# A change to a kernel

A Trainium2 kernel in raw Bass. Each change is traced through the code before it is run; then its result is given, and at the end why.

## The inputs

From the reference program:

~~~python
D_MODEL = 1024
BATCH = 1
SEQ = 512
DEPTH = 1
GDN_HEADS = 8
GDN_HEAD_DIM = 128
GDN_WIDTH = GDN_HEADS * GDN_HEAD_DIM
GDN_CHUNK = 64
CONV_K = 5
DIL_GROUPS = ((128, 1), (512, 4), (2048, 16))
DIL_N_GROUPS = 3
DIL_HEADS_PER_GROUP = 4
DIL_HEADS = DIL_N_GROUPS * DIL_HEADS_PER_GROUP
DIL_HEAD_DIM = 128
DIL_WIDTH = DIL_HEADS * DIL_HEAD_DIM
DIL_OUT_WIDTH = DIL_HEADS_PER_GROUP * DIL_HEAD_DIM
DIL_BLOCK = 64
REL_BUCKETS = 32
REL_MAX_DIST = 1024
D_FF = 4 * D_MODEL
EPS = 1e-6
NEG = -1e30
C_QA = 0
C_KA = C_QA + GDN_WIDTH
C_VA = C_KA + GDN_WIDTH
C_ZA = C_VA + GDN_WIDTH
C_AF = C_ZA + GDN_WIDTH
C_AB = C_AF + GDN_HEADS
C_BF = C_AB + GDN_HEADS
C_BB = C_BF + GDN_HEADS
C_QB = C_BB + GDN_HEADS
C_KB = C_QB + DIL_WIDTH
C_VB = C_KB + DIL_WIDTH
C_GA = C_VB + DIL_WIDTH
C_GB = C_GA + D_MODEL
IN_COLS = C_GB + D_MODEL
GRID_W = 64
HEAD_DIM = 64
RWKV_HEADS = 8
RWKV_WIDTH = RWKV_HEADS * HEAD_DIM
DECAY_RANK = 64
ICLR_RANK = 64
GATE_RANK = 128
NA_HEADS = 8
N_GROUPS = 4
def setup_inputs(seed=0):
    out = dict(first_inputs(seed))
    for name, value in second_inputs(seed + 1).items():
        if name != "x":
            out[name + "_2"] = value
    return out
def setup_inputs(seed=0):
    import zlib
    import numpy as np
    out = dict(_drawn_inputs(seed))
    spreads = {}
    factors = {'norm1_g_2': 5.305,
     'w_up_f_2': 3.574,
     'w_up_b_2': 3.596,
     'k_a_2': 2.777,
     'lnx_g_2': 64.0,
     'lnx_b_2': 64.0,
     'q_gain_2': 25.886,
     'k_gain_2': 27.119,
     'rpb_2': 31.662,
     'b_gate_2': 25.955,
     'norm2_g_2': 11.932,
     'b_router_group_2': 64.0,
     'b_router_expert_2': 28.2,
     'k_k_2': 7.341}
    for name, (base, spread) in spreads.items():
        noise = np.random.default_rng([zlib.crc32(name.encode()), seed]).standard_normal(out[name].shape)
        drawn = base * np.exp(spread * noise) if base else spread * noise
        out[name] = __import__('jax').numpy.asarray(drawn.astype(out[name].dtype))
    for name, factor in factors.items():
        out[name] = (out[name] * factor).astype(out[name].dtype)
    return out
~~~

## The kernel

This version passes the check below. Parts that the changes do not touch are left out, as marked.

~~~python
import math
from contextlib import ExitStack, contextmanager
from collections import namedtuple
import numpy as np
import concourse.bass as bass
from concourse import mybir
F32 = mybir.dt.float32
F32R = mybir.dt.float32r
ALU = mybir.AluOpType
ACT = mybir.ActivationFunctionType
AX = mybir.AxisListType.X
U32 = mybir.dt.uint32
ds = bass.ds
P = 128
T = 512
NT = T // P
D = 1024
# ... lines 18 to 30 left out
LINES, LINE = 9, 2 * P - 1
# ... lines 32 to 35 left out
NAROW, NAR = 64, 8
NEXP, NGRP, DE = 32, 4, 256
# ... lines 38 to 105 left out
    def link(self, ins):
        self.n += 1
        ins.then_inc(self.sem, 1)
        self.eng.wait_ge(self.sem, self.n)
# ... lines 110 to 113 left out
class Phase:
# ... lines 115 to 127 left out
    def sb(self, name, shape, dt=F32):
        return self.ctx.enter_context(self.nc.sbuf_tensor(f"{self.name}_{name}", shape, dt))
    def banks(self, n=8):
        return [self.ctx.enter_context(self.nc.psum_tensor(f"{self.name}_bank{i}", [P, 512], F32)) for i in range(n)]
# ... lines 132 to 140 left out
def norm_phase(nc, G, name, gain, first=None, gains=None, parts=None, early=()):
    with Phase(nc, name, "gain_in const_in set_ x_ready xsq xroot h_ready turned parted early_in chain") as ph:
# ... lines 143 to 148 left out
        bank = ph.banks()
        block = ph.block()
        done = 1 if gains is not None else 0
        own = lnw[:, 1 if gains is not None else 0]
# ... lines 153 to 168 left out
        def _(act):
            def squares(t):
                if first is not None:
                    act.wait_ge(x_in[t], 16)
                elif t >= 2:
                    act.wait_ge(s.x_ready, t - 1)
                act.activation(h[:, t, :], G.X[:, t, :], ACT.Square, accum_out=ss[:, 3, t:t + 1]).then_inc(s.xsq, 1)
                act.wait_ge(s.xsq, t + 1 - done)
                if first is not None:
                    act.wait_ge(s.set_, 4)
                act.activation(ss[:, 4, t:t + 1], ss[:, 3, t:t + 1], ACT.Sqrt, bias=G.eps[:, 0:1], scale=1.0 / D).then_inc(s.xroot, 1)
            def take(t):
                for half in range(2):
                    act.wait_ge(s.turned, 2 * t + half + 1)
                    dst = (G.hT[:] if parts is None else parts[0][:])[:, 4 * half:4 * half + 4, t * P:(t + 1) * P]
# ... lines 184 to 248 left out
    for half in range(2):
# ... lines 250 to 253 left out
def attention_phase(nc, G, w_in, rel_bias, hot, band, lines_dram, early):
    W9, CH = 9, 10
    with Phase(nc, "att", "small line_mm lines_ready lines_out toep h_h h_l hi lo proj copied logits logits_taken "
# ... lines 257 to 267 left out
        Y = G.Y[:].rearrange("p t d -> p (t d)")
        wr = Y[:, 0:2 * D].rearrange("p (b k c) -> p b k c", b=2, k=KT)
        PT = Y[:, 2 * D:2 * D + 12 * P].rearrange("p (b c) -> p b c", b=2)
        st = ph.sb("st", [P, SIG, 4])
        bank = ph.banks()
        block = ph.block()
        LW = LINE + 1
# ... lines 275 to 303 left out
        def _(pool):
            for r in range(DHG * W9):
# ... lines 306 to 315 left out
                if 5 <= r < 5 + DHG:
# ... lines 317 to 319 left out
                    src = bass.AP(tensor=lines_dram.tensor, offset=lines_dram.offset + h * LINES * LW,
# ... lines 321 to 323 left out
        def _(pe):
            def chunk(i, c):
# ... lines 326 to 328 left out
                dst = bank[g % 2]
# ... lines 330 to 343 left out
            def logits(a, tail=False):
                i, rho, b = a // SIG, a % SIG, a // SIG % 2
                pe.wait_ge(s.copied, i * CH + (CH if tail else 6))
                if a:
                    pe.wait_ge(s.logits_taken, a - 1 if tail and rho else a)
                b0, b1 = logits_banks(a, tail)
                pe.matmul(b0[:, :], q[b][:, 0, rho, :], k_[b][:, 0, :, :], start=True, stop=True)
                pe.matmul(b1[:, 0:P], q[b][:, 1, rho, :], k_[b][:, 1, rho, :], start=True, stop=True)
                pe.matmul(b1[:, P:2 * P], q[b][:, 2, rho, :], k_[b][:, 2, rho, :], start=True, stop=True).then_inc(s.logits, 1)
            def turn(a):
                pe.wait_ge(s.p_ready, a + 1)
                if a:
                    pe.wait_ge(s.pt_ready, a)
                for j in range(6):
                    ins = pe.transpose(bank[4 + j // 4][:, (j % 4) * P:(j % 4 + 1) * P], L[:, a % SIG, j * P:(j + 1) * P], G.c("ident"))
                ins.then_inc(s.turned, 1)
# ... lines 360 to 398 left out
        def _(act):
# ... lines 400 to 411 left out
            def copy(i, c):
# ... lines 413 to 416 left out
                src = bank[g % 2]
# ... lines 418 to 428 left out
            def turn(a):
                act.wait_ge(s.turned, a + 1)
                if a >= 2:
                    act.wait_ge(s.out, a - 1)
                act.activation(PT[:, a % 2, 0:512], bank[4][:, :], ACT.Copy)
                act.activation(PT[:, a % 2, 512:768], bank[5][:, 0:256], ACT.Copy).then_inc(s.pt_ready, 1)
# ... lines 435 to 519 left out
def products(pe, bank, left, right, pairs, start=True, stop=True):
    for n, (l, r) in enumerate(pairs):
        pe.matmul(bank, left(0, l), right(0, r), start=(start and n == 0), stop=False)
        pe.matmul(bank, left(0, l), right(1, r), start=False, stop=False)
        ins = pe.matmul(bank, left(1, l), right(0, r), start=False, stop=(stop and n == len(pairs) - 1))
# ... lines 525 to 530 left out
def gdn_phase(nc, G, w_in, dt_row, alog_row, convw, norm_col, hh, hl, gc_dram, nt_dram, inv_dram, early, gate_cols, gates_dram, logits_back):
    with Phase(nc, "gdn", "small h_h h_l ab abs_ sc1 sc2 sc3 gd cum cums expd gt turned gts gc_out gcb hi lo proj conv sq vs zs "
# ... lines 533 to 546 left out
        rn = ph.sb("rn", [P, 2, T])
        qT = ph.sb("qT", [P, T])
        kT = ph.sb("kT", [P, 2, T])
# ... lines 550 to 567 left out
        bank = ph.banks()
        block = ph.block()
        xr, yr, hr = (a.rearrange("p a b -> p (a b)") for a in (G.X[:], G.Y[:], G.hT[:]))
        TW = xr.rearrange("p (b m n c) -> p b m n c", b=2, m=4, n=NT)
# ... lines 572 to 580 left out
        raw = [first[0], first[1]] + [wr[:, r % 2] for r in range(2, nblocks)]
# ... lines 582 to 616 left out
        def _(sp):
# ... lines 618 to 627 left out
            def decay_rows(h):
# ... lines 629 to 631 left out
                src = bass.AP(tensor=gc_dram.tensor, offset=gc_dram.offset + h * 16 * P, ap=[[0, P], [1, 16 * P]])
# ... lines 633 to 642 left out
            for p in periods:
# ... lines 644 to 648 left out
                if h is not None:
# ... lines 650 to 652 left out
                    for b in range(NBLK):
                        c0 = slice(b * HB, (b + 1) * HB)
                        src = NTm[c0, h % 2].rearrange("p d n c -> p (d n) c")
# ... lines 656 to 668 left out
                if h is not None:
# ... lines 670 to 679 left out
                    for b in range(NBLK):
                        c0 = slice(b * HB, (b + 1) * HB)
                        dst = TW[c0, h % 2].rearrange("p m n c -> p (m n) c")
# ... lines 683 to 706 left out
        def _(pool):
# ... lines 708 to 712 left out
            def solve(h, between=None):
                pool.wait_ge(s.nt_out, 128 * (h + 1))
                pool.tensor_tensor(NTm[:, h % 2, 0], NTm[:, h % 2, 0], NTm[:, h % 2, 1], ALU.add).then_inc(s.nadd, 1)
                X = XX[:, 0]
# ... lines 717 to 786 left out
        def _(pe):
# ... lines 788 to 792 left out
            def fill(n):
                for _ in range(n):
                    if not todo:
                        return
                    r, k = todo.pop(0)
                    if k == 0:
                        pe.wait_ge(s.lo, r + 1)
                        if r >= 2:
                            pe.wait_ge(*emptied(r - 2))
                    if r == 0:
                        pe.wait_ge(s.h_l, k + 1)
                    ins = products(pe, bank[r % 2][:, :], lambda part, k: ws[:, r % 2, part, k, :], lambda part, k: (hh, hl)[part][:, k, :],
                                   [(k, k)], start=(k == 0), stop=(k == KT - 1))
                    if k == KT - 1:
                        ins.then_inc(s.proj, 1)
# ... lines 808 to 827 left out
            def squares(h):
                pe.wait_ge(s.sq, 2 * h + 1)
                if h == 0:
                    pe.wait_ge(s.gts, 1)
                elif h >= 2:
                    pe.wait_ge(s.r, 6 * (h - 1))
                    pe.wait_ge(s.vn, 8 * (h - 1))
                pe.matmul(bank[4][:, :], G.c("ones"), sq[:, 0, :], start=True, stop=True).then_inc(s.ssq, 1)
                pe.wait_ge(s.sq, 2 * h + 2)
                pe.matmul(bank[5][:, :], G.c("ones"), sq[:, 1, :], start=True, stop=True).then_inc(s.ssq, 1)
# ... lines 838 to 1100 left out
        def _(dve):
# ... lines 1102 to 1132 left out
            def take_yz(i, l):
                A, C, B, N = (TW[:, i % 2, m] for m in (AN, CT, BT, CN))
# ... lines 1135 to 1262 left out
def merge_from_logits(nc, G, name, w_a, w_b, gate_view, w_out, parts, gates_dram, wg, wa, sg, wb_room, out_room, gate_bias=None):
    ka, kb = w_a.shape[0] // P, w_b.shape[0] // P
    last = KT - 1
    with Phase(nc, name, "o_h o_l gate_h first_l second_l gate_in bias_in a_h a_l b_h b_l gate_mm a_mm b_mm sig part mixed next_in") as ph:
# ... lines 1267 to 1274 left out
        bank = ph.banks()
# ... lines 1276 to 1355 left out
        def _(act):
# ... lines 1357 to 1361 left out
            def high_b(q):
# ... lines 1363 to 1365 left out
                act.activation(wbs[:, q % 2, 0], wb[:, q % 2], ACT.Copy).then_inc(s.b_h, 1)
            def split(k):
                act.activation(oh[:, k, :], branch[k], ACT.Copy).then_inc(s.o_h, 1)
# ... lines 1369 to 1385 left out
            act.activation(wgs[:, 0, 0], wg[0], ACT.Copy).then_inc(s.gate_h, 1)
# ... lines 1387 to 1390 left out
            act.activation(wgs[:, 1, 0], wg[1], ACT.Copy).then_inc(s.gate_h, 1)
# ... lines 1392 to 1421 left out
def out_phase(nc, G, name, w_out, rows, gain, ms, out_room, branch_gain=None, parts=None, first_up=None, rows_dram=None, router=None):
    with Phase(nc, name, "w_h w_l m_h m_l done bsq mean broot gain_in x_ready xsq xroot h_ready turned parted up_in up_h up_l "
# ... lines 1424 to 1429 left out
        bank = ph.banks()
# ... lines 1431 to 1472 left out
        def _(pe):
# ... lines 1474 to 1477 left out
            def turn(t):
                pe.wait_ge(s.h_ready, t + 1)
                turn_rows(pe, bank[2 * t:2 * t + 2], h[:, t, :], G.c("ident"), s.turned)
            def route(t):
                if router is not None:
# ... lines 1483 to 1487 left out
                    ins.then_inc(s.logits, 1)
# ... lines 1489 to 1511 left out
        def _(act):
# ... lines 1513 to 1522 left out
            def squares(t):
                act.wait_ge(s.x_ready, t + 1)
                act.activation(h[:, t, :], G.X[:, t, :], ACT.Square, accum_out=ss[:, 3, t:t + 1]).then_inc(s.xsq, 1)
                act.wait_ge(s.xsq, t + 1)
                act.activation(ss[:, 4, t:t + 1], ss[:, 3, t:t + 1], ACT.Sqrt, bias=G.eps[:, 0:1], scale=1.0 / D).then_inc(s.xroot, 1)
            def take(t):
                for half in range(2):
                    act.wait_ge(s.turned, 2 * t + half + 1)
                    dst = (G.hT[:] if parts is None else parts[0][:])[:, 4 * half:4 * half + 4, t * P:(t + 1) * P]
                    act.activation(dst, four(bank[2 * t + half]), ACT.Copy).then_inc(s.parted, 1)
            for k in range(KT):
                act.wait_ge(w_ready[k % 4], 16 * (k // 4) + 16)
                act.activation(ws[:, k, 0], wr[:, out_room[k % 4], :], ACT.Copy).then_inc(s.w_h, 1)
                act.activation(ms[:, k, 0], G.mT[:, k, :], ACT.Copy).then_inc(s.m_h, 1)
# ... lines 1537 to 1544 left out
            else:
# ... lines 1546 to 1553 left out
                act.activation(ms[:, :, 0, 0:DE], first_up[0][:], ACT.Copy).then_inc(s.up_h, 1)
# ... lines 1555 to 1573 left out
        def _(dve):
# ... lines 1575 to 1578 left out
            def residual(t):
                if branch_gain is not None:
# ... lines 1581 to 1583 left out
                    for half in range(2):
                        c0 = slice(half * 512, (half + 1) * 512)
# ... lines 1586 to 1590 left out
                else:
                    dve.wait_ge(x_in[t], 16)
                    for half in range(2):
                        c0 = slice(half * 512, (half + 1) * 512)
# ... lines 1595 to 1602 left out
            def take(t):
                for half in range(2):
                    cols = slice(4 * half, 4 * half + 4), slice(t * P, (t + 1) * P)
                    dve.wait_ge(s.parted, 2 * t + half + 1)
                    dve.tensor_tensor(parts[1][:, cols[0], cols[1]], four(bank[2 * t + half]), parts[0][:, cols[0], cols[1]], ALU.subtract)
            def logits(t):
                if t == 0:
                    dve.wait_ge(s.route_in, 32)
                dve.wait_ge(s.logits, t + 1)
                dve.tensor_tensor(lg[:, t, :], bank[2 * t][:, 0:NGRP + NEXP], brt[:], ALU.add)
# ... lines 1613 to 1615 left out
            if branch_gain is None:
# ... lines 1617 to 1620 left out
                for t in range(2, NT):
                    residual(t)
                    normed(t)
                    if router is not None:
                        logits(t - 2)
                if router is not None:
                    logits(2)
                    logits(3)
# ... lines 1629 to 1645 left out
def ffn_phase(nc, G, groups, view_up, view_down, hh, hl, wu, wus0, gains, gain_rows):
    with Phase(nc, "ff", "up_in down_in up_h up_l down_h down_l up relu square he_h he_l down added gain_in "
# ... lines 1648 to 1653 left out
        bank = ph.banks()
# ... lines 1655 to 1725 left out
        def _(act):
            act.sem_inc(s.relu, 4)
            def high_up(i, j):
# ... lines 1729 to 1732 left out
                act.activation(wus[j][0], wu[:], ACT.Copy).then_inc(s.up_h, 1)
            def high_down(i, j):
# ... lines 1735 to 1737 left out
                act.activation(wds[:, j, 0], wd[:], ACT.Copy).then_inc(s.down_h, 1)
            def units(i, j):
# ... lines 1740 to 1752 left out
                act.activation(hes[:, j, 0], he, ACT.Copy).then_inc(s.he_h, 1)
# ... lines 1754 to 1826 left out
def router_phase(nc, G, lg, rows, expert, place, weight, weights):
    NR, PAD, ROUND = NGRP + NEXP, 16, 8388608.0
    with Phase(nc, "rt", "dif e1 e2 picked counted sel listed chain") as ph:
# ... lines 1830 to 1846 left out
        bank = ph.banks(3)
# ... lines 1848 to 1873 left out
        def _(dve):
# ... lines 1875 to 1910 left out
            for m in range(5):
                src, dst, at = sums[:, m % 2], sums[:, 1 - m % 2], PAD - (1 << m)
                c.link(dve.tensor_tensor(dst[:, PAD:PAD + NEXP], src[:, PAD:PAD + NEXP], src[:, at:at + NEXP], ALU.add))
# ... lines 1914 to 1967 left out
def moe_phase(nc, G, weights, rows, expert, rows_dram, y_dram):
    with Phase(nc, "moe", "turned hg_in act_s hid turned2 heT gu down y0 y1") as ph:
# ... lines 1970 to 1972 left out
        bank = ph.banks()
# ... lines 1974 to 2024 left out
        def _(pe):
            def turn(q):
                j = q % 2
                pe.wait_ge(h_in[j], q // 2 * 16 + 16)
                for half in range(2):
                    if q or half:
                        pe.wait_ge(s.act_s, q * 2 + half - 1)
                    for k in range(4):
                        kk = 4 * half + k
                        ins = pe.transpose(bank[half][:, k * P:(k + 1) * P], hg[:, j].rearrange("p (c k) -> p k c", k=KT)[:, kk], G.c("ident"))
                    ins.then_inc(s.turned, 1)
            def gate_up(q):
# ... lines 2037 to 2044 left out
                for k in range(KT):
                    for e in range(2):
                        half = slice(e * HALF, (e + 1) * HALF)
# ... lines 2048 to 2057 left out
            def down(q):
# ... lines 2059 to 2062 left out
                for half in range(2):
                    if q:
                        pe.wait_ge(s.y0 if half == 0 else s.y1, q)
                    for f in range(2):
                        for e in range(2):
                            r = slice(e * HALF, (e + 1) * HALF)
# ... lines 2069 to 2071 left out
            turn(0)
            gate_up(0)
            turn(1)
            for q in range(PAIRS):
# ... lines 2076 to 2078 left out
                if q + 2 < PAIRS:
                    turn(q + 2)
                down(q)
        @block.scalar
        def _(act):
            def rows_in(q):
                j = q % 2
                for half in range(2):
# ... lines 2087 to 2089 left out
                    act.activation(hgT[:, j, 4 * half:4 * half + 4, :], four(bank[half]), ACT.Copy).then_inc(s.act_s, 1)
# ... lines 2091 to 2096 left out
            def take(q):
# ... lines 2098 to 2101 left out
                act.activation(yo[:, j, 0:512], bank[5][:, :], ACT.Copy).then_inc(s.y0, 1)
# ... lines 2103 to 2171 left out
def grid_attention_phase(nc, G, w_in, rpb, gains, hh, hl, x_dram, early):
    PAIR, UNITS = 4, 8
    with Phase(nc, "na", "toep small hi lo proj copied sqd ssq lnd rn qk vtr vtok masked logits taken negmax expd "
               "p_ready turned pt out out_taken bias_ready spill early_in chain achain") as ph:
        s = ph.s
        w_ready = ph.sems("w_ready", 2)
        toep = ph.sems("toep", PAIR)
        ws = ph.sb("ws", [P, 2, 2, KT, P], F32R)
        bias = ph.sb("bias", [P, 8, 14, 64])
        gn = ph.sb("gn", [P, 2])
# ... lines 2182 to 2191 stand in the diff
        Y = G.Y[:].rearrange("p t d -> p (t d)")
        wr = Y[:, 0:2048].rearrange("p (b k c) -> p b k c", b=2, k=KT)
        L = Y[:, 2048:4096].rearrange("p (r c) -> p r c", r=4)
# ... lines 2195 to 2200 stand in the diff
                if r < 2:
                    sp.sem_inc(w_ready[r], 16)
                elif r < last:
                    sp.wait_ge(s.lo, r - 1)
                    c0 = cols[r % 3] + r // 3 * P
                    sp.dma_start(wr[:, r % 2], wv[:, :, c0:c0 + P]).then_inc(w_ready[r % 2], 16)
            def rows(i):
                for h in (2 * i, 2 * i + 1):
                    for half in range(2):
                        src = bass.AP(tensor=rpb.tensor, offset=rpb.offset + (h * 15 + 1 - half) * 127, ap=[[1, 64], [127, 14], [1, 64]])
                        sp.dma_start(bias[64 * half:64 * half + 64, h], src).then_inc(toep[i], 16)
            load(0)
            load(1)
            sp.dma_start(gn[:], gains).then_inc(s.small, 16)
# ... lines 2215 to 2220 left out
            for dst, view in early:
                sp.dma_start(dst, view).then_inc(s.early_in, 16)
# ... lines 2223 to 2230 left out
        def _(pe):
            todo = []
            def fill(n):
                for _ in range(n):
                    if not todo:
                        return
                    i, b, k = todo.pop(0)
                    r = 3 * i + b
                    if k == 0:
                        pe.wait_ge(s.lo, r + 1)
                        if b == 0 and i:
                            pe.wait_ge(s.vtok, i)
                        elif b == 1 and i:
                            pe.wait_ge(s.lnd, 2 * i)
                        elif b == 2:
                            pe.wait_ge(s.lnd, 2 * i + 1)
                    ins = products(pe, bank[b % 2][:, :], lambda part, k: ws[:, r % 2, part, k, :], lambda part, k: (hh, hl)[part][:, k, :],
                                   [(k, k)], start=(k == 0), stop=(k == KT - 1))
                    if k == KT - 1:
                        ins.then_inc(s.proj, 1)
            def squares(i, n):
                pe.wait_ge(s.sqd, 2 * i + n + 1)
                pe.matmul(bank[n][:, :], G.c("blk64"), sq[:, n, :], start=True, stop=True).then_inc(s.ssq, 1)
            def turn_v(i):
                pe.wait_ge(s.copied, 3 * i + 3)
                for n in range(NT):
                    ins = pe.transpose(bank[0][:, n * P:(n + 1) * P], raw[:, 2, n * P:(n + 1) * P], G.c("ident"))
                ins.then_inc(s.vtr, 1)
# ... lines 2259 to 2270 stand in the diff
                pe.wait_ge(s.p_ready, a + 1)
                if a >= 2:
                    pe.wait_ge(s.pt, a - 1)
                for n in range(NT):
# ... lines 2275 to 2313 stand in the diff
            c = Chain(act, s.achain)
            def higher(r):
                if r < last:
                    act.wait_ge(w_ready[r % 2], 16 * (r // 2) + 16)
                    if r >= 2:
                        act.wait_ge(s.proj, r - 1)
                    act.activation(ws[:, r % 2, 0], wr[:, r % 2], ACT.Copy).then_inc(s.hi, 1)
            def take(i, n):
                act.wait_ge(s.proj, 3 * i + n + 1)
                if n < 2 and i:
                    act.wait_ge(s.qk, 2 * i)
                elif n == 2 and i:
                    act.wait_ge(s.vtr, i)
                act.activation(raw[:, n, :], bank[n % 2][:, :], ACT.Copy).then_inc(s.copied, 1)
                if n < 2:
                    act.wait_ge(s.copied, 3 * i + n + 1)
                    act.activation(sq[:, n, :], raw[:, n, :], ACT.Square).then_inc(s.sqd, 1)
            def root(i, n):
                act.wait_ge(s.ssq, 2 * i + n + 1)
                act.activation(rn[:, n, :], bank[n][:, :], ACT.Ln, bias=G.eps[:, 0:1], scale=1.0 / 64).then_inc(s.lnd, 1)
                act.wait_ge(s.lnd, 2 * i + n + 1)
                act.activation(rn[:, n, :], rn[:, n, :], ACT.Exp, scale=-0.5).then_inc(s.rn, 1)
            def take_v(i):
                act.wait_ge(s.vtr, i + 1)
                if i >= 2:
                    act.wait_ge(s.out, UNITS * (i - 1))
                act.activation(v[:, i % 2], four(bank[0]), ACT.Copy).then_inc(s.vtok, 1)
            def exps(a):
                act.wait_ge(s.negmax, a + 1)
# ... lines 2343 to 2351 stand in the diff
            take(0, 0)
            higher(2)
            take(0, 1)
            higher(3)
            root(0, 0)
            root(0, 1)
            take(0, 2)
# ... lines 2359 to 2361 left out
            for i in range(PAIR):
                more = i + 1 < PAIR
                for m in range(UNITS):
                    a = UNITS * i + m
                    if a + 1 < PAIR * UNITS:
                        exps(a + 1)
                    turn(a)
                    if not more:
# ... lines 2370 to 2380 left out
                    elif m == 5:
                        take(i + 1, 2)
                        higher(3 * i + 7)
                    elif m == 6:
                        take_v(i + 1)
        @block.vector
        def _(dve):
# ... lines 2388 to 2401 stand in the diff
            def column_mask(i):
                dve.wait_ge(toep[i], 16 * 4)
                bf = bias[:, 2 * i:2 * i + 2].rearrange("p h x c -> p (h x) c")
                dve.tensor_tensor(bf, bf, G.c("colmask").unsqueeze(1).to_broadcast([P, 2 * 14, 64]), ALU.add).then_inc(s.masked, 1)
# ... lines 2406 to 2412 stand in the diff
                    dve.wait_ge(s.turned, a - 3)
                dve.wait_ge(s.logits, a + 1)
                dve.tensor_tensor(L[:, r, :].rearrange("p (x c) -> p x c", c=64), bank[2 + a % 3][:, :].rearrange("p (x c) -> p x c", c=64),
                                  bias[:, 2 * i + e, 6 - 2 * t:14 - 2 * t, :], ALU.add).then_inc(s.taken, 1)
                dve.wait_ge(s.taken, a + 1)
                c.link(dve.tensor_reduce(st[:, r, 0:1], L[:, r, :], AX, ALU.max))
                dve.tensor_scalar(st[:, r, 1:2], st[:, r, 0:1], -1.0, None, ALU.mult).then_inc(s.negmax, 1)
            def divide(a):
                if a >= PAIR * UNITS:
                    return
                r = a % 4
                dve.wait_ge(s.expd, a + 1)
                c.link(dve.reciprocal(st[:, r, 3:4], st[:, r, 2:3]))
                dve.tensor_scalar(L[:, r, :], L[:, r, :], st[:, r, 3:4], None, ALU.mult).then_inc(s.p_ready, 1)
            def take_out(i):
# ... lines 2428 to 2434 stand in the diff
            unit_q(0)
            unit_k(0)
            masked(0)
            masked(1)
            divide(0)
            for i in range(PAIR):
                for m in range(UNITS):
                    a = UNITS * i + m
# ... lines 2443 to 2453 left out
def rwkv_phase(nc, G, w_in, A, hh, hl, ob_dram, nt_dram, inv_dram, early, gate_cols, gates_dram, logits_back):
    HR, PAIR, LORA = 64, 4, 3
    with Phase(nc, "rw", "w_in small set_ spill hi lo proj mid shift th up lwa sg af cum ex sq ssq rnl rn ar bz gr_n ntm nt_out nt_in "
# ... lines 2457 to 2472 left out
        RV = ph.sb("RV", [P, 2, NT, P])
        TT = ph.sb("TT", [P, 4, 2, NT, P])
        kk = ph.sb("kk", [P, T])
        sq = ph.sb("sq", [P, T])
        rn = ph.sb("rn", [P, T])
# ... lines 2478 to 2491 left out
        bank = ph.banks()
        block = ph.block()
        xr, hr = (a.rearrange("p a b -> p (a b)") for a in (G.X[:], G.hT[:]))
        GA = xr[:, 0:2048].rearrange("p (e d n c) -> p e d n c", e=2, d=2, n=NT)
        NN = xr[:, 2048:4096].rearrange("p (d e n c) -> p d e n c", d=2, e=2, n=NT)
# ... lines 2497 to 2509 left out
        raw = [hr[:, q * D:q * D + D].rearrange("p (k c) -> p k c", k=KT) for q in range(2)]
# ... lines 2511 to 2535 left out
        def hd(e):
            return slice(HR * e, HR * e + HR)
# ... lines 2538 to 2555 left out
        def _(sp):
# ... lines 2557 to 2569 left out
            for dst, src in ((mul[:], A.mu_lora), (mu[:], A.mu_rkv), (par[:], A.rw_par), (a0[:], A.a0), (gup[:], A.g_up[0]),
                             (wup[0:HR, 0], A.w_up_f[0]), (wup[HR:P, 1], A.w_up_b[0]), (aup[0:HR, 0], A.a_up_f[0]),
                             (aup[HR:P, 1], A.a_up_b[0]), (w0[:, 0], bcast_rows(A.w0_f, 1, RW)), (w0[:, 1], bcast_rows(A.w0_b, 1, RW))):
                sp.dma_start(dst, src).then_inc(s.small, 16)
# ... lines 2574 to 2576 left out
            for p in periods:
# ... lines 2578 to 2596 left out
                if g is not None:
                    sp.wait_ge(s.ntm, 4 * g + 4)
                    for b in range(NBLK):
                        c0 = slice(b * HB, (b + 1) * HB)
                        src = NN[c0].rearrange("p d e n c -> p (d e n) c")
                        sp.dma_start(nt_rows[(b % 2) * 4 + b // 2], src[:, :, c0]).then_inc(s.nt_out, 16)
# ... lines 2603 to 2615 left out
                    for b in range(NBLK):
                        c0 = slice(b * HB, (b + 1) * HB)
                        dst = TT[c0].rearrange("p m e n c -> p (m e n) c")
                        sp.dma_start(dst[:, :, c0], inv_rows[(b % 2) * 4 + b // 2]).then_inc(s.inv_in, 16)
            sp.wait_ge(s.yy, PAIR - 1)
            for dst, view in early:
                sp.dma_start(dst, view).then_inc(s.gate_in, 16)
            sp.wait_ge(s.yz, 6 * PAIR)
            sp.wait_ge(s.gate_out, 16 * 4)
            for dst, q in logits_back:
                sp.dma_start(dst, gates_dram[q]).then_inc(s.gate_in, 16)
# ... lines 2627 to 2634 left out
        def _(pool):
            c = Chain(pool, s.pchain)
            def lower(q):
                if q < nblocks:
                    pool.wait_ge(s.hi, q + 1)
                    pool.tensor_tensor(ws[:, q % 2, 1], raw[q] if q < 2 else wr[:], ws[:, q % 2, 0], ALU.subtract).then_inc(s.lo, 1)
# ... lines 2641 to 2651 left out
            def solve(g):
                X = XX[:, 0]
# ... lines 2654 to 2703 left out
        def _(pe):
            todo = []
            def fill(n):
                for _ in range(n):
                    if not todo:
                        return
                    q, k = todo.pop(0)
                    if k == 0:
                        pe.wait_ge(s.lo, q + 1)
                        if q >= 2:
                            pe.wait_ge(*emptied(q - 2))
                        if q in begun[1:]:
                            g = begun.index(q)
                            pe.wait_ge(s.tok, 7 * g)
                            pe.wait_ge(s.vb, g)
                    ins = products(pe, bank[q % 2][:, :], lambda part, k: ws[:, q % 2, part, k, :], lambda part, k: (hh, hl)[part][:, k, :],
                                   [(k, k)], start=(k == 0), stop=(k == KT - 1))
                    if k == KT - 1:
                        ins.then_inc(s.proj, 1)
# ... lines 2723 to 2754 left out
            def squares(g):
                pe.wait_ge(s.sq, g + 1)
                pe.wait_ge(s.ex, 4 * g + 2)
                pe.matmul(bank[7][:, :], G.c("blk64"), sq[:], start=True, stop=True).then_inc(s.ssq, 1)
# ... lines 2759 to 2780 left out
            def gram(out, left, right, e):
                for n in range(NT):
                    c0 = slice(n * P, (n + 1) * P)
# ... lines 2784 to 2799 left out
            def gram_t(g, m):
# ... lines 2801 to 2810 left out
                for n in range(NT):
                    c0 = slice(n * P, (n + 1) * P)
# ... lines 2813 to 2816 left out
            def job(g, t):
# ... lines 2818 to 2828 left out
                elif t < 5:
# ... lines 2830 to 2832 left out
                    src = B(d) if t < 2 else Kz[:, d]
                    for n in range(NT):
                        ins = pe.transpose(b[:, n * P:(n + 1) * P], src[:, n * P:(n + 1) * P], G.c("ident"))
# ... lines 2836 to 2843 left out
            def values(g, d):
# ... lines 2845 to 2847 left out
                for n in range(NT):
                    for e in range(2):
                        c0 = slice(n * P, (n + 1) * P)
# ... lines 2851 to 2885 left out
            def outputs(i, st):
                for d in range(2):
                    n = chunk(d, st)
                    c0 = slice(n * P, (n + 1) * P)
# ... lines 2890 to 2897 left out
            fill(3 * KT)
            for o in range(16):
                up(o)
                fill(1 + o % 2)
            for p in periods:
                i, g = stages(p)
                todo = [(q, k) for q in range(begun[p + 1], begun[p + 2]) for k in range(KT)]
                if i is not None:
                    fill(16)
                    x_mm(i, 0)
                    fill(3)
                    yz_mm(i, 0)
                    fill(5 if g is not None else 3)
# ... lines 2911 to 2913 left out
                fill(3 if g is not None else 2)
                if i is not None:
                    yz_mm(i, 1)
                fill(5 if g is not None else 3)
# ... lines 2918 to 2921 left out
                fill(3 if g is not None else 2)
                if g is not None:
                    squares(g)
# ... lines 2925 to 2927 left out
                fill(5 if g is not None else 3)
                if g is not None:
                    cums(g, 3)
                if i is not None:
                    for st in range(NT):
# ... lines 2933 to 2938 left out
                        if g is None:
                            fill(2)
                        states(i, st)
                        outputs(i, st)
                        if g is None:
                            fill(1)
# ... lines 2945 to 2957 left out
                if g is None:
                    fill(2)
# ... lines 2960 to 2972 left out
                if g is None:
                    fill(2)
# ... lines 2975 to 2993 left out
        def _(act):
            def higher(q):
                if q < nblocks:
# ... lines 2997 to 2999 left out
                    act.activation(ws[:, q % 2, 0], raw[q] if q < 2 else wr[:], ACT.Copy).then_inc(s.hi, 1)
            def middle(q):
# ... lines 3002 to 3005 left out
                act.activation(goal(q), bank[number[q] % 2][:, :], ACT.Copy, scale=tap(q, 1)).then_inc(s.mid, 1)
# ... lines 3007 to 3019 left out
            def root(g):
                act.wait_ge(s.ssq, g + 1)
                act.activation(rn[:], bank[7][:, :], ACT.Ln, bias=G.eps[:, 2:3]).then_inc(s.rnl, 1)
                act.wait_ge(s.rnl, g + 1)
                act.activation(rn[:], rn[:], ACT.Exp, scale=-0.5).then_inc(s.rn, 1)
# ... lines 3025 to 3028 left out
            def gate(u):
# ... lines 3030 to 3033 left out
                act.activation(gst[:], bank[q % 2][:, :], ACT.Copy).then_inc(s.gs, 1)
            def take(g, t):
                act.wait_ge(s.job, 7 * g + t + 1)
                src = four(bank[(g + t) % 2])
                if t == 0 and g == 0:
                    act.wait_ge(s.spill, 16)
                if t == 2:
                    act.activation(vz[:, 0:HR], bank[(g + t) % 2][:, 0:HR], ACT.Copy)
                dst = (tk[:, 0, 0], tk[:, 1, 0], vtok[:], tk[:, 0, 1], tk[:, 1, 1], RV[:, 0], RV[:, 1])[t]
                act.activation(dst, src, ACT.Copy).then_inc(s.tok, 1)
# ... lines 3044 to 3074 left out
            for p in periods:
# ... lines 3076 to 3109 left out
                if i is not None:
                    for st in range(NT):
                        for d in range(2):
                            act.wait_ge(s.uu, 8 * i + 2 * st + d + 1)
                            act.activation(un[:, d, st % 2, :], bank[3 + 2 * d][:, 0:P], ACT.Copy, scale=-1.0).then_inc(s.un, 1)
# ... lines 3115 to 3120 left out
                    act.activation(ysb[:], bank[6][:, :], ACT.Copy).then_inc(s.yc, 1)
# ... lines 3122 to 3135 left out
                if i is not None:
                    act.wait_ge(s.var, i + 1)
                    act.activation(rn[:], bank[7][:, :], ACT.Ln, bias=G.eps[:, 1:2], scale=1.0 / HR).then_inc(s.rvl, 1)
                    act.wait_ge(s.rvl, i + 1)
                    act.activation(rn[:], rn[:], ACT.Exp, scale=-0.5).then_inc(s.rv, 1)
# ... lines 3141 to 3148 left out
        def _(dve):
            c = Chain(dve, s.chain)
            def neighbours(q):
                dve.wait_ge(s.mid, q + 1)
                dst, src = goal(q), bank[number[q] % 2]
                c.link(dve.scalar_tensor_tensor(dst[:, 1:T], src[:, 0:T - 1], tap(q, 0), dst[:, 1:T], ALU.mult, ALU.add))
                dve.scalar_tensor_tensor(dst[:, 0:T - 1], src[:, 1:T], tap(q, 2), dst[:, 0:T - 1], ALU.mult, ALU.add).then_inc(s.shift, 1)
# ... lines 3156 to 3173 left out
            def unit(g):
                dve.wait_ge(s.rn, g + 1)
                c.link(dve.scalar_tensor_tensor(kk[:], rkv[:, 1, :], par[:, g, 0:1], rn[:], ALU.mult, ALU.mult))
# ... lines 3177 to 3187 left out
            def systems(g, e):
                for d in range(2):
                    m = 2 * e + d
                    dve.wait_ge(s.gr_n, 4 * g + m + 1)
                    src = four(bank[(g % 2, 7, 1 - g % 2, g % 2)[m]])
                    dve.tensor_tensor((NTc, Xs)[d][:, e], src, over4(strict[d]), ALU.mult).then_inc(s.ntm, 1)
# ... lines 3194 to 3204 left out
            def masks(g, a, z):
                for m in range(a, z):
# ... lines 3207 to 3215 left out
                    dst = temp[d][:, e] if kind else GA[:, e, d]
                    dve.tensor_tensor(dst, four(bank[2 + m % 4]), over4(strict[d] if kind == 1 else incl[d]), ALU.mult).then_inc(s.gm, 1)
# ... lines 3218 to 3221 left out
            def states(i, st):
                for d in range(2):
                    by = sc[:, i % 2, d, chunk(d, st):chunk(d, st) + 1]
                    dve.wait_ge(s.su, 6 * i + 2 * st + d + 1)
                    src = bank[2 + 2 * d][:, P:2 * P]
                    if st:
                        c.link(dve.tensor_tensor(St[:, d, :], S[:, d, (st - 1) % 2, :], src, ALU.add))
                        src = St[:, d, :]
                    dve.scalar_tensor_tensor(S[:, d, st % 2, :], src, by, G.c("blk64"), ALU.mult, ALU.mult).then_inc(s.st, 1)
# ... lines 3231 to 3367 left out
def branches(nc, G, n):
    with nc.sbuf_tensor(f"obT{n}", [P, NT, T], F32) as G.obT, nc.sbuf_tensor(f"oaT{n}", [P, KT, T], F32) as G.oaT:
        yield
def build(nc, A, out):
    lines_dram = nc.dram_tensor("bias_lines", (4, LINES * (LINE + 1)), F32, kind="Internal").ap()
    rows_dram = nc.dram_tensor("token_rows", (T, D), F32, kind="Internal").ap()
    gc_dram = nc.dram_tensor("decay_rows", (P, P), F32, kind="Internal").ap()
# ... lines 3375 to 3382 left out
    with ExitStack() as ctx:
        G = Shared()
        G.const = ctx.enter_context(nc.sbuf_tensor("const", [P, NCONST], F32))
        G.X = ctx.enter_context(nc.sbuf_tensor("X", [P, NT, D], F32))
        G.hT = ctx.enter_context(nc.sbuf_tensor("hT", [P, KT, T], F32))
        G.c = lambda n, a=0, b=None: G.const[:, CC[n][0] + a:CC[n][0] + (CC[n][1] if b is None else b)]
        G.eps = ctx.enter_context(nc.sbuf_tensor("eps", [P, 4], F32))
        G.Y = ctx.enter_context(nc.sbuf_tensor("Y", [P, NT, D], F32))
# ... lines 3391 to 3396 left out
        logits, gate_room = (G.X[:].rearrange("p a b -> p (a b)")[:, a:a + 2 * D].rearrange("p (j n t) -> p j n t", j=2, n=2) for a in (0, 2 * D))
# ... lines 3398 to 3401 left out
        with nc.sbuf_tensor("obT1", [P, NT, T], F32) as G.obT:
# ... lines 3403 to 3405 left out
            with nc.sbuf_tensor("oaT1", [P, KT, T], F32) as G.oaT, nc.sbuf_tensor("hh1", [P, KT, T], F32R) as hh, \
                    nc.sbuf_tensor("hl1", [P, KT, T], F32R) as hl:
# ... lines 3408 to 3415 left out
        with nc.sbuf_tensor("split1", [P, KT, 2, T], F32R) as ms, nc.sbuf_tensor("hh3", [P, KT, T], F32R) as hh, \
                nc.sbuf_tensor("hl3", [P, KT, T], F32R) as hl, nc.sbuf_tensor("wu", [P, KT, DE], F32) as wu:
# ... lines 3418 to 3422 left out
        with branches(nc, G, 2):
            with nc.sbuf_tensor("hh2", [P, KT, T], F32R) as hh, nc.sbuf_tensor("hl2", [P, KT, T], F32R) as hl:
# ... lines 3425 to 3433 left out
        logits = ctx.enter_context(nc.sbuf_tensor("logits", [P, NT, NGRP + NEXP], F32))
        with nc.sbuf_tensor("split2", [P, KT, 2, T], F32R) as ms:
# ... lines 3436 to 3469 left out
~~~

## The check

Each version is built for the chip and then run in the instruction-level simulator with its race detector on. The run must end, and the outputs must be finite and agree with the reference within bounds. A version can fail by a data race, a semaphore race, a deadlock, NaN or inf, wrong values, a read of memory that it has not written, or a refusal by the build. The simulator fills memory that was never written with NaN and refuses most reads of bytes that still belong to an earlier tile.

## Change 1, to the kernel above

~~~diff
--- before.py
+++ after.py
@@ -2182,10 +2182,10 @@
         raw = ph.sb("raw", [P, 3, T])
         sq = ph.sb("sq", [P, 2, T])
         rn = ph.sb("rn", [P, 2, T])
-        qz = ph.sb("qz", [P, 2, 2, T])
+        qT = ph.sb("qT", [P, 2, T])
         kT = ph.sb("kT", [P, 2, T])
         v = ph.sb("v", [P, 2, NT, P])
-        PT = ph.sb("PT", [P, 2, T])
+        PT = ph.sb("PT", [P, 4, T])
         st = ph.sb("st", [P, 4, 4])
         bank = ph.banks()
         block = ph.block()
@@ -2195,6 +2195,10 @@
         cols = (N_Q, N_K, N_V)
         wv = w_in.rearrange("(k p) c -> p k c", p=P)
         last = 3 * PAIR
+        def unit(a):
+            return a // UNITS, a % 2, a % UNITS // 2
+        def own(e):
+            return slice(64 * e, 64 * e + 64)
         @block.sync
         def _(sp):
             def load(r):
@@ -2259,12 +2263,16 @@
             def logits(a):
                 if a >= PAIR * UNITS:
                     return
-                i, e, t = a // UNITS, a % UNITS // 4, a % 4
+                i, _, t = unit(a)
                 pe.wait_ge(s.qk, 2 * i + 2)
-                if a >= 3:
-                    pe.wait_ge(s.taken, a - 2)
-                pe.matmul(bank[2 + a % 3][:, :], qz[:, i % 2, e, t * P:(t + 1) * P], kT[:, i % 2, :],
-                          start=True, stop=True).then_inc(s.logits, 1)
+                if a >= 2:
+                    pe.wait_ge(s.taken, a - 1)
+                for half in range(2):
+                    c0 = slice(half * 256, half * 256 + 256)
+                    for e in range(2):
+                        ins = pe.matmul(bank[2 + (a + e) % 3][:, c0], qT[own(e), i % 2, t * P:(t + 1) * P], kT[own(e), i % 2, c0], start=True, stop=True)
+                        if half:
+                            ins.then_inc(s.logits, 1)
             def turn(a):
                 if a >= PAIR * UNITS:
                     return
@@ -2275,39 +2283,44 @@
                     ins = pe.transpose(bank[5 + a % 2][:, n * P:(n + 1) * P], L[:, a % 4, n * P:(n + 1) * P], G.c("ident"))
                 ins.then_inc(s.turned, 1)
             def values(a):
-                i, e, t = a // UNITS, a % UNITS // 4, a % 4
-                pe.wait_ge(s.pt, a + 1)
+                i, _, t = unit(a)
+                pe.wait_ge(s.pt, a + 2)
                 pe.wait_ge(s.vtok, i + 1)
                 if a % UNITS == 0 and i:
                     pe.wait_ge(s.out_taken, i)
                 for n in range(NT):
-                    ins = pe.matmul(bank[7][64 * e:64 * e + 64, t * P:(t + 1) * P], v[:, i % 2, n, 64 * e:64 * e + 64],
-                                    PT[:, a % 2, n * P:(n + 1) * P], start=(n == 0), stop=(n == NT - 1))
-                ins.then_inc(s.out, 1)
+                    for e in range(2):
+                        ins = pe.matmul(bank[7][own(e), t * P:(t + 1) * P], v[:, i % 2, n, own(e)],
+                                        PT[:, (a + e) % 4, n * P:(n + 1) * P], start=(n == 0), stop=(n == NT - 1))
+                        if n == NT - 1:
+                            ins.then_inc(s.out, 1)
             todo = [(0, b, k) for b in range(3) for k in range(KT)]
             fill(16)
             squares(0, 0)
             squares(0, 1)
             fill(8)
             turn_v(0)
-            for a in range(3):
-                logits(a)
+            logits(0)
+            logits(2)
             turn(0)
+            turn(1)
             for i in range(PAIR):
                 more = i + 1 < PAIR
                 todo = [(i + 1, b, k) for b in range(3) for k in range(KT)] if more else []
-                for m in range(UNITS):
+                for m in range(0, UNITS, 2):
                     a = UNITS * i + m
                     if more and m == 2:
                         squares(i + 1, 0)
+                    if more and m == 4:
+                        squares(i + 1, 1)
                     if more and m == 6:
                         turn_v(i + 1)
-                    fill((3, 3, 3, 2, 2, 0, 0, 0)[m])
-                    turn(a + 1)
-                    logits(a + 3)
-                    fill((3, 2, 2, 2, 2, 0, 0, 0)[m])
-                    if more and m == 3:
-                        squares(i + 1, 1)
+                    logits(a + 4)
+                    fill((4, 4, 2, 0)[m // 2])
+                    turn(a + 2)
+                    fill((4, 3, 2, 0)[m // 2])
+                    turn(a + 3)
+                    fill((3, 2, 0, 0)[m // 2])
                     values(a)
         @block.scalar
         def _(act):
@@ -2343,9 +2356,9 @@
                 act.activation(L[:, a % 4, :], L[:, a % 4, :], ACT.Exp, bias=st[:, a % 4, 1:2], accum_out=st[:, a % 4, 2:3]).then_inc(s.expd, 1)
             def turn(a):
                 act.wait_ge(s.turned, a + 1)
-                if a >= 2:
-                    act.wait_ge(s.out, a - 1)
-                act.activation(PT[:, a % 2, :], bank[5 + a % 2][:, :], ACT.Copy).then_inc(s.pt, 1)
+                if a >= 4:
+                    act.wait_ge(s.out, a - 3)
+                act.activation(PT[:, a % 4, :], bank[5 + a % 2][:, :], ACT.Copy).then_inc(s.pt, 1)
             higher(0)
             act.preload_act_table_set("natural_log_exp_and_others")
             higher(1)
@@ -2388,14 +2401,10 @@
             c = Chain(dve, s.chain)
             def unit_q(i):
                 dve.wait_ge(s.rn, 2 * i + 1)
-                dst = qz[:, i % 2].rearrange("p e (r c) -> p e r c", c=NAROW)
-                src, by = (a.rearrange("p (r c) -> p r c", c=NAROW)[:, :, ::-1] for a in (raw[:, 0, :], rn[:, 0, :]))
+                dst, src, by = (a.rearrange("p (r c) -> p r c", c=NAROW) for a in (qT[:, i % 2, :], raw[:, 0, :], rn[:, 0, :]))
                 if i >= 2:
                     dve.wait_ge(s.logits, UNITS * (i - 1))
-                for e in range(2):
-                    own = slice(64 * e, 64 * e + 64)
-                    ins = dve.scalar_tensor_tensor(dst[own, e], src[own], gn[own, 0:1], by[own], ALU.mult, ALU.mult)
-                ins.then_inc(s.qk, 1)
+                dve.scalar_tensor_tensor(dst, src[:, :, ::-1], gn[:, 0:1], by[:, :, ::-1], ALU.mult, ALU.mult).then_inc(s.qk, 1)
             def unit_k(i):
                 dve.wait_ge(s.rn, 2 * i + 2)
                 dve.scalar_tensor_tensor(kT[:, i % 2, :], raw[:, 1, :], gn[:, 1:2], rn[:, 1, :], ALU.mult, ALU.mult).then_inc(s.qk, 1)
@@ -2406,7 +2415,7 @@
             def masked(a):
                 if a >= PAIR * UNITS:
                     return
-                i, e, t, r = a // UNITS, a % UNITS // 4, a % 4, a % 4
+                (i, e, t), r = unit(a), a % 4
                 if a % UNITS == 0:
                     dve.wait_ge(s.masked, i + 1)
                 if a >= 4:
@@ -2428,7 +2437,6 @@
                 dve.wait_ge(s.out, UNITS * (i + 1))
                 src = bank[7][:, :].rearrange("p (r c) -> p r c", c=NAROW)[:, :, ::-1]
                 dve.tensor_scalar(G.obT[:, i, :].rearrange("p (r c) -> p r c", c=NAROW), src, 1.0, None, ALU.mult).then_inc(s.out_taken, 1)
-            c.link(dve.memset(qz[:], 0.0))
             dve.wait_ge(s.small, 16)
             c.link(dve.tensor_scalar(gn[:, 0:1], gn[:, 0:1], 64 ** -0.5, None, ALU.mult))
             column_mask(0)
~~~

### Trace

**1. The diff, hunk by hunk.**
- Buffers: `qz` [P,2,2,T] becomes `qT` [P,2,T], and `PT` goes from 2 to 4 slots.
- Helpers: `unit(a)` gives (a//8, a%2, a%8//2), and `own(e)` gives partitions 64e to 64e+63.
- PE `logits(a)`: four K=64 matmuls for units a and a+1 into `bank[2 + (a + e) % 3]`, with waits on `qk` and `taken`.
- PE `values(a)`: two units per call, interleaved over e, in bank 7, waiting for `pt` at a+2.
- PE schedule: pairs of units, new `fill` counts, moved `squares`, and turns 0 and 1 ahead of the loop.
- ACT `turn`: slot a%4, and `out >= a - 3` from a=4.
- DVE: `unit_q` is one instruction over 128 partitions, `masked` uses `unit`, and the `qz` memset goes.

**2. Space and names.** `qz` took 8192 bytes per partition and `qT` takes 4096. `PT` grows from 4096 to 8192. The net is zero. `own` was a local in `unit_q` and is now a phase-level function; the local is removed, so nothing shadows it.

**3. Does `qT` carry the same numbers without the zero halves?** Formerly K=128 with zeros in the other head's rows. Now `qT[own(e), ...]` and `kT[own(e), ...]` contract only that head's 64 rows, which gives the same sum. Both operands start at partition 0 or 64, legal row positions. `unit_q` writes all 128 partitions before `qk` rises, so the memset has no remaining reader. In `unit_q` both sources are reversed and the destination is not, as before. Slot reuse: `unit_q(2)` waits `logits >= 8`, which is all of i=0.

**4. Do the row tiles collide in a PSUM bank?** The two e matmuls use different row tiles and may run together. The Trainium skill's PSUM page forbids different row tiles in one bank at the same time.
- Pair 0: e=0 writes bank 2 and e=1 writes bank 3; both halves keep that assignment.
- Pair 2: bank 4 for e=0, bank 2 for e=1. `taken >= 1` means unit 0 has left bank 2.
- Pair 4: banks 3 and 4 need units 1 and 2 gone; `taken >= 3` covers both.
- Pair 30: banks 2 and 3 need units 27 and 28 gone; `taken >= 29` covers units 0 to 28.

No bank is shared by two live tiles.

**5. The `start=True` on each half.** The second half's start clears the bank's written bits, not its data, and neither half accumulates later. Columns 0:256 therefore survive. Only the half-1 matmuls increment, e=0 to a+1 and e=1 to a+2. PE matmuls complete in program order, so `masked(a)` at `logits >= a + 1` sees both halves of its bank.

**6. Bank 7 with interleaved groups.** For n=0 both e start a group, one on partitions 0–63 and one on 64–127. Would the second start clear the first's bits? The zero region is the bank times the quadrants written: 0–1 against 2–3. They are independent, and column tiles may share a bank. A later t clears bits over finished columns only, whose data remains. `out` rises once per unit, so 8(i+1) still means a finished group of eight.

**7. `PT` and `L` reuse.** ACT `turn(4)` writes slot 0 after `out >= 1`, which is unit 0 done; `turn(31)` waits `out >= 28`, unit 27 done. `values(a)` waits `pt >= a + 2`, so both slots are filled. `masked(a)` rewrites `L` after `turned >= a - 3`, which covers the transpose of unit a-4. PE `turn(a)` reuses bank 5 or 6 after `pt >= a - 1`.

**8. Start-up order.** `logits(2)` needs unit 0 taken, which `masked(0)` supplies from `logits(0)`. `turn(1)` needs `p_ready` 2, hence `exps(1)`, which ACT issues before its own `turn(0)`. DVE's printed prefix runs `masked(0)`, `masked(1)`, `divide(0)`, so its loop leads by two and one; the body is not printed.

**9. Does a middle trip hang on the fills?** The fills total 11, 9, 4, which is 24.
- m=0: 4, `turn(2)`, 4, so the q block is complete before `turn(3)`. A `take(i+1, 0)` in ACT unit 1 comes after `exps(2)`, which `turn(2)` needs.
- m=2: the count reaches 15, then `turn(4)`, then 18. `take(i+1, 1)` is satisfied before `turn(5)`. If it sits in unit 3, `exps(4)` precedes it.
- m=4: 20, 22, `turn(6)`, 24, `turn(7)`. The printed `take(i + 1, 2)` sits in unit 5 after `exps(6)`, which is what `turn(6)` needs; `exps(7)` follows, for `turn(7)`. It closes with one fill to spare.
- m=6: `turn_v` precedes `take_v` in unit 6, and `exps(7)` was already given.

The exact units of the first two takes and of the roots are left out. Earlier placements, such as take 0 in unit 0, would hang; nothing printed says so.

**10. `logits(8)` at m=4 waits `qk >= 2(i+1)+2`.** `squares(i+1, 1)` is issued at the head of that trip. It needs `sqd` from the k take, whose block was complete at 18. ACT reaches unit 4 or 5, since turns 4 and 5 were issued. DVE can run `masked(7)` from pair 6, with `turned >= 4` met. Thus `unit_k` is reachable before `masked(8)`.

**11. `take_out` against `turn(9)`.** At m=6, PE issues `turn(8)` and `turn(9)` before `values(6)`. `turn(9)` needs `divide(9)`, in DVE's next-i trip. A `take_out(i)` at m=7 would wait for `values(6)` and hang. Deferred to m=0 after the divide, or to m=1, it closes, because `values(8)` only then waits for `out_taken`. The call is in left-out lines and is not guessed.

**12. Bank 0 and bank 1.** `squares(i+1, 0)` writes bank 0 after q was copied (`sqd`). The v block waits `lnd >= 2(i+1)+1` before bank 0. `squares(i+1, 1)` uses bank 1 while v accumulates in bank 0. Nothing overlaps.

**13. Weighing.** No certain fault appears. The riskiest new access is the e=1 logits matmul entering a bank that another row tile filled, closed by `pe.wait_ge(s.taken, a - 1)`. The residual risk is a hang through the unprinted places of `take_out` and the ACT takes. The forecast is that the version should pass, with a deadlock as the main alternative.

Verdict before the run: it passes the check (chance of passing: 77 in 100).

### Result

The version passed the check. It also gave the right result on a Trainium2 chip.

## Why change 1 passed

A near version deadlocked:

~~~text
DeadlockException: Deadlock detected!
simulate(): machine quiescent with 15 timeline(s) still parked — deadlock:
  Core 0: ACT waits for PE, PE waits for DVE, DVE waits for ACT.
  The program has branches, so an instruction said to be still to come may never run.
  Core 0: ACT is stuck at I-10777 (Activation, kernel.py:2346): na_ssq (Sem107) is 3 and must be >= 4. PE I-10158 (Matmult, kernel.py:2257) would add 1, but comes 22 instructions after I-10134, where PE is stuck; 4 more instructions would add to it.
  Core 0: PE is stuck at I-10134 (EventSemaphore, j
~~~

From that version to this one:

~~~diff
--- before.py
+++ after.py
@@ -2312,4 +2312,6 @@
                     if more and m == 2:
                         squares(i + 1, 0)
+                    if more and m == 4:
+                        squares(i + 1, 1)
                     if more and m == 6:
                         turn_v(i + 1)
@@ -2318,6 +2320,4 @@
                     turn(a + 2)
                     fill((4, 3, 2, 0)[m // 2])
-                    if more and m == 4:
-                        squares(i + 1, 1)
                     turn(a + 3)
                     fill((3, 2, 0, 0)[m // 2])
~~~

The change could most easily break on one cycle. At m=4 PE issues `logits(a + 4)`, which for i=0 is `logits(8)`, and it waits `pe.wait_ge(s.qk, 2 * i + 2)` with i=1, so 4. The fourth `qk` increment comes from `unit_k(1)`, which waits for `rn` at 4. That comes from ACT's `root(1, 1)`, which waits for `ssq` at 4, and that count comes from PE's own `squares(1, 1)`. On one in-order PE queue `squares(i + 1, 1)` must therefore stand before `logits(a + 4)`. The head-of-trip lines `if more and m == 4: squares(i + 1, 1)` put it there.

The near version had it after `turn(a + 2)`, behind `logits(8)`. Its message fits: ACT is stuck at an Activation waiting for `na_ssq` at 4 while it is 3, the matmul that would add 1 comes 22 instructions after PE's stuck point, and PE waits for DVE, which waits for ACT. The message is cut before it names PE's semaphore; `qk` is likely. The rule comes from the code's waits, and the message confirms the cycle.

The two row tiles of a pair write separate PSUM banks through `bank[2 + (a + e) % 3]`, and `pe.wait_ge(s.taken, a - 1)` keeps them out of a bank whose earlier unit has not been taken. The chip result is reported separately and was right.

The trace in hindsight. The forecast was right. Step 10 decided it: `logits(8)` needs `qk` at 4, and `squares(i+1, 1)` stands at the head of that trip. It did not say that the opposite order is a certain hang, and step 13 named the row-tile bank entry as riskiest instead.

Step 9 is false in "one fill to spare": the fills run 20, 22, `turn(6)`, 24, `turn(7)`. The v block ends in the fill directly before `turn(7)`, so no later fill could serve `take(i + 1, 2)`.

Steps 9, 10 and 11 rested on left-out lines: the places of the first two takes, the roots, `unit_k` and `take_out`. The pass settles that those places do not deadlock.

To carry over. When a PE schedule is regrouped so that a look-ahead matmul crosses into the next block, follow its wait back through DVE and ACT, and check that every PE instruction this chain needs is issued earlier on PE's queue.
